# A change to a kernel

A Trainium2 kernel in raw Bass. Each change is traced through the code before it is run; then its result is given, and at the end why.

## The inputs

From the reference program:

~~~python
D_MODEL = 1024
BATCH = 1
SEQ = 512
DEPTH = 2
N_HEADS = 16
HEAD_DIM = 64
ATTN_WIDTH = N_HEADS * HEAD_DIM
DILATED_PATTERNS = ((128, 1), (512, 4), (2048, 16))
N_GROUPS = len(DILATED_PATTERNS)
FOX_Q_BLOCK = 128
ROT_DIM = HEAD_DIM // 4
ROPE_THETA = 500000.0
D_FF = -(-8 * D_MODEL // (3 * 256)) * 256
RMS_EPS = 1e-6
NEG_INF = -1e30
N_MIXERS = 2
N_A_LAYERS = (DEPTH + 1) // 2
N_B_LAYERS = DEPTH // 2
N_LRU = (DEPTH + 1) // 2
N_RET = DEPTH // 2
D_RNN = 3 * D_MODEL // 2
N_GATE_BLOCKS = 16
BLOCK_W = D_RNN // N_GATE_BLOCKS
CONV_W = 4
C_RG = 8.0
RET_HEADS = D_MODEL // 256
QK_HEAD = 256
V_HEAD = 2 * QK_HEAD
QK_DIM = RET_HEADS * QK_HEAD
V_DIM = RET_HEADS * V_HEAD
CHUNK = 128
ROPE_BASE = 10000.0
GN_EPS = 1e-5
_drawn_inputs = setup_inputs
def setup_inputs(seed=0):
    out = dict(first_inputs(seed))
    for name, value in second_inputs(seed + 1).items():
        if name != "x":
            out[name + "_2"] = value
    return out
def setup_inputs(seed=0):
    import zlib
    import numpy as np
    out = dict(_drawn_inputs(seed))
    spreads = {}
    factors = {'a_norm': 3.685, 'b_norm': 3.298, 'lru_b_a_2': 8.0, 'lru_b_x_2': 7.492}
    for name, (base, spread) in spreads.items():
        noise = np.random.default_rng([zlib.crc32(name.encode()), seed]).standard_normal(out[name].shape)
        drawn = base * np.exp(spread * noise) if base else spread * noise
        out[name] = __import__('jax').numpy.asarray(drawn.astype(out[name].dtype))
    for name, factor in factors.items():
        out[name] = (out[name] * factor).astype(out[name].dtype)
    return out
~~~

## The kernel

This version passes the check below. Parts that the changes do not touch are left out, as marked.

~~~python
from contextlib import ExitStack
import numpy as np
import concourse.bass as bass
from concourse import mybir
F32 = mybir.dt.float32
F32R = mybir.dt.float32r
ALU = mybir.AluOpType
ACT = mybir.ActivationFunctionType
AX = mybir.AxisListType
P = 128
T = 512
TB = T // P
D = 1024
DT = D // P
NH = 16
HD = 64
FT = 22
LT = 12
# ... lines 19 to 22 left out
RING = 5
UNIT = 8 * P
# ... lines 25 to 32 left out
VEC = {}
# ... lines 34 to 37 left out
    VEC[_name] = _n
    _n += _count
NVEC = _n
# ... lines 41 to 43 left out
GATE_BLOCKS = [(0, 0), (1, 0), (0, 1), (1, 1), (2, 1), (1, 2), (2, 2)]
def program(nc, ws, x, vec, cst, sel, turn_a, turn_r, decay, post1, out):
    with ExitStack() as ctx:
        def sem(name):
            return ctx.enter_context(nc.semaphore(name))
        top = [nc.sbuf_base + (-nc.sbuf_base) % 512]
# ... lines 50 to 62 left out
        WL = sb("WL", [P, RING, UNIT], F32R, at=ring_at)
        WH = sb("WH", [P, RING, UNIT], F32R)
        VC = sb("VC", [P, NVEC])
# ... lines 66 to 86 left out
        A_Q = a("A_Q", [P, 2, 4, T])
        keys_at = a.at
        A_K = a("A_K", [P, 2, 4, T])
# ... lines 90 to 143 left out
        gates = nc.dram_tensor("gates", (NH, T), F32, kind="Internal").ap()
        a = Arena()
        conv_at = a.at
        CH = a("CH", [P, LT, T], F32R)
        CL = a("CL", [P, LT, T], F32R)
# ... lines 149 to 151 left out
        L_R, L_I, L_A = [], [], []
# ... lines 153 to 184 left out
        PS = ctx.enter_context(nc.psum_tensor("PS", [P, 8, 512], F32))
        ident = CST[:, IDENT:IDENT + P]
        ones = CST[:, ONES:ONES + P]
        landed = [sem(f"landed{i}") for i in range(RING)]
        hi_ready = sem("hi_ready")
        lo_ready = sem("lo_ready")
        unit_used = sem("unit_used")
# ... lines 192 to 212 left out
        xr_ready, xc_ready, conv_step, ch_ready, cl_ready = (
            sem("xr_ready"), sem("xc_ready"), sem("conv_step"), sem("ch_ready"), sem("cl_ready"))
        lg_ready, lsg_ready, lgs_ready = sem("lg_ready"), sem("lsg_ready"), sem("lgs_ready")
        ls_step, ls_exp, ls_ready = sem("ls_step"), sem("ls_exp"), sem("ls_ready")
        sig_done, ae_done, q_done, sqrt_done, xs_done, ix_done, bt_done, h_done, y_done = (
            sem("sig_done"), sem("ae_done"), sem("q_done"), sem("sqrt_done"), sem("xs_done"), sem("ix_done"),
            sem("bt_done"), sem("h_done"), sem("y_done"))
# ... lines 220 to 280 left out
        first = [("merge", 0, t, j) for t in range(4) for j in range(3)]
# ... lines 282 to 285 left out
        def last(kind, *rest):
# ... lines 287 to 336 left out
        PROJECTED = [("q", 0, 0), ("q", 0, 1), ("f", 0, 0), ("k", 0, 0), ("k", 0, 1)] + [("v", 0, j) for j in range(4)]
# ... lines 338 to 391 left out
        z_step, gate_done, sq_gain, fin_done = sem("z_step"), sem("gate_done"), sem("sq_gain"), sem("fin_done")
# ... lines 393 to 437 left out
        def at_l(name, j, i):
            return U["L"] + L_ORDER.index((name, j, i))
# ... lines 440 to 442 left out
        block = ctx.enter_context(nc.Block())
        @block.sync
        def _(sp):
# ... lines 446 to 451 left out
            for u in range(UNITS):
# ... lines 453 to 457 left out
                if u >= RING:
                    sp.wait_ge(unit_used, u - RING + 1)
                parts = source(u)
                for i, part in enumerate(parts):
# ... lines 462 to 464 left out
                    sp.dma_start(slot, part).then_inc(landed[u % RING], 16)
# ... lines 466 to 472 left out
        def _(pe):
            def unit(u, kpair, hi, lo, bank, first, last, stationary, ready=None, free=None):
                s = u % RING
                pe.wait_ge(lo_ready, u + 1)
# ... lines 477 to 479 left out
                for kk, o in order:
# ... lines 481 to 485 left out
                    if stationary:
                        cols = slice(kk * T + o * P, kk * T + (o + 1) * P)
                        pairs = [(WH[:, s, cols], hi[:, k, :]), (WH[:, s, cols], lo[:, k, :]),
                                 (WL[:, s, cols], hi[:, k, :])]
                    else:
                        cols = slice(kk * T, (kk + 1) * T)
# ... lines 492 to 496 left out
                mm.then_inc(unit_used, 1)
# ... lines 498 to 528 left out
            def weight_rows(s, kk, o, hi, lo, k, bank, first, last):
                cols = slice(256 * kk + o * P, 256 * kk + (o + 1) * P)
# ... lines 531 to 533 left out
            def pair_unit(u, k0, hi, lo, bank, first, last, ready=None, every=2):
                pe.wait_ge(lo_ready, u + 1)
                for kk in range(4):
# ... lines 537 to 540 left out
                    if kk == 3:
                        mm.then_inc(unit_used, 1)
                    if kk % every == every - 1:
                        yield
            def value_unit(u, j, g, half, first, last):
                cols = WH[:, u % RING, :], WL[:, u % RING, :]
                for kk in range(2):
                    wh, wl = (c[:, kk * T:(kk + 1) * T] for c in cols)
                    for o in (2 * half, 2 * half + 1):
                        xh = token_block(XH[:, 2 * j + kk, :], g, o)
                        xl = token_block(XL[:, 2 * j + kk, :], g, o)
                        pe.matmul(PS[:, o, :], xh, wh, start=first and kk == 0, stop=False)
                        pe.matmul(PS[:, o, :], xh, wl, start=False, stop=False)
                        mm = pe.matmul(PS[:, o, :], xl, wh, start=False, stop=last and kk == 1)
                return mm
            def projected(m):
                u, g = U["A"] + 12 * m, A_BODIES[m][1]
                for n in range(4):
                    if m == 0 and n == 3:
                        pe.wait_ge(rb_var, 1)
                    elif m and n >= 2:
                        pe.wait_ge(rot_sh, 8 * m + 2 * n - 2)
                    elif m:
                        pe.wait_ge(v_ready, 4 * m - 2 + 2 * n)
                    elif n:
# ... lines 566 to 569 left out
                for j, half in ((0, 0), (1, 0), (0, 1), (1, 1), (2, 0), (2, 1), (3, 0), (3, 1)):
                    pe.wait_ge(lo_ready, u + 8 + j + 1)
                    if j == 0 and half:
                        pe.wait_ge(rot_sh, 8 * m + 8 if m else 4)
                    elif j == 0:
                        pe.wait_ge(rot_sh, 8 * m + 6 if m else 2)
                    mm = value_unit(u + 8 + j, j, g, half, j == 0, j == 3)
                    if half:
                        mm.then_inc(unit_used, 1)
                    elif j == 3:
                        mm.then_inc(v_half, 1)
                    yield
            def attend(e):
# ... lines 583 to 585 left out
                if kind == "scores":
# ... lines 587 to 591 left out
                    for qb, kbs, c in segs:
                        for h in range(2):
                            rows = slice(HD * h, HD * h + HD)
                            mm = pe.matmul(PS[:, bank + h, c:c + P * len(kbs)], A_Q[rows, m % 2, pair, qb * P:(qb + 1) * P],
                                           A_K[rows, m % 2, pair, kbs[0] * P:(kbs[-1] + 1) * P], start=True, stop=True)
                    mm.then_inc(front_done, 1)
                elif kind == "turned":
# ... lines 599 to 606 left out
                elif kind == "values":
# ... lines 608 to 614 left out
                    for qb, kbs, c in segs:
                        for j, kb in enumerate(kbs):
                            for h in range(2):
                                col = HD * (2 * pair + h)
                                mm = pe.matmul(PS[HD * h:HD * h + HD, O_BANK, qb * P:(qb + 1) * P],
                                               A_V[:, kb, col:col + HD], A_PT[:, h, c + j * P:c + (j + 1) * P],
                                               start=j == 0, stop=j == len(kbs) - 1)
                    mm.then_inc(pv_done, 1)
                elif kind == "weights":
# ... lines 624 to 630 left out
                elif kind == "turn":
# ... lines 632 to 635 left out
                elif kind == "merge" and ENTRIES[e][1]:
# ... lines 637 to 639 left out
                    pe.wait_ge(front_used, FRONT[ENTRIES.index(("turn", half))] + 1)
# ... lines 641 to 666 left out
            for q in range(4):
# ... lines 668 to 672 left out
                pe.wait_ge(lo_ready, u + 1)
                for kk in range(2):
                    k = 2 * (q % 2) + kk
                    x_ready(1)(4 + k)
                    for o in range(4):
                        cols = slice(kk * T + o * P, kk * T + (o + 1) * P)
# ... lines 679 to 681 left out
                        pe.matmul(bank, WH[:, u % RING, cols], A_YH[:, k, :], start=k == 0, stop=False)
                        pe.matmul(bank, WH[:, u % RING, cols], A_YL[:, k, :], start=False, stop=False)
                        mm = pe.matmul(bank, WL[:, u % RING, cols], A_YH[:, k, :], start=False, stop=k == 3)
                        if kk == 1 and o == 3:
                            mm.then_inc(unit_used, 1)
# ... lines 687 to 693 left out
            def swiglu(layer, v, s):
                f, dn = U[f"F{layer}"], U[f"D{layer}"]
                first = 4 * layer
                for j in range(11):
# ... lines 698 to 700 left out
                    group(f + 4 * j, 4, XH, XL, first if j % 2 == 0 else 4 - first, ready=x_ready(v),
                          between=None if j else {3: lambda: statistics(s, 7 - first)},
# ... lines 703 to 707 left out
                for d in range(2):
                    if d:
                        pe.wait_ge(u_ready, 11 * layer + 11)
                    group(dn + 11 * d, 11, HH, HL, first if d else 4 - first, ready=hidden)
# ... lines 712 to 719 left out
            pe.wait_ge(lo_ready, u + 3)
            pe.wait_ge(r_done, 19)
            s = (u + 2) % RING
            for k in range(DT):
                cols = slice(k * P, (k + 1) * P)
                pe.matmul(PS[:, 6, :], WH[:, s, cols], XH[:, k, :], start=k == 0, stop=False)
                pe.matmul(PS[:, 6, :], WH[:, s, cols], XL[:, k, :], start=False, stop=False)
                mm = pe.matmul(PS[:, 6, :], WL[:, s, cols], XH[:, k, :], start=False, stop=k == DT - 1)
            mm.then_inc(unit_used, 1)
# ... lines 729 to 737 left out
            def forget_values(half, banks, steps):
                first = U["BF"] + PROJECTED.index(("v", half, 0))
                for j in range(4):
                    u = first + j
                    pe.wait_ge(lo_ready, u + 1)
                    for pair in range(2):
                        if j == 0 and half:
                            pe.wait_ge(bq_ready, 10 + 2 * pair)
                        for kk in range(2):
                            k = 2 * j + kk
                            for o in (2 * pair, 2 * pair + 1):
                                bank = PS[:, banks[o], :]
                                xh, xl = XH[:, k, o * P:(o + 1) * P], XL[:, k, o * P:(o + 1) * P]
                                wh, wl = (w[:, u % RING, kk * T:(kk + 1) * T] for w in (WH, WL))
# ... lines 752 to 756 left out
                            if kk == 1 and pair == 1:
                                mm.then_inc(unit_used, 1)
# ... lines 759 to 763 left out
            for j, _ in enumerate(forget_values(0, (0, 1, 6, 7), False)):
# ... lines 765 to 770 left out
            def forget_projected():
                for i, (name, c, j) in enumerate(PROJECTED[9:]):
                    u = U["BF"] + 9 + i
                    if name == "v":
                        if j == 0:
                            yield from forget_values(1, (0, 1, 2, 3), True)
                        continue
# ... lines 778 to 782 left out
                    elif j == 0:
# ... lines 784 to 789 left out
                for d in range(2):
# ... lines 791 to 797 left out
                    pe.wait_ge(lo_ready, u + 3)
                    for i in range(2):
                        for kk in range(2):
                            ready(4 + kk)
                            for o in range(2):
                                cols = slice(kk * T + 256 * i + o * P, kk * T + 256 * i + (o + 1) * P)
                                hi, lo = B_OH[:, 4 + kk, :], B_OL[:, 4 + kk, :]
                                bank, s = PS[:, 2 * i + o, :], (u + 2) % RING
                                pe.matmul(bank, WH[:, s, cols], hi, start=False, stop=False)
                                pe.matmul(bank, WH[:, s, cols], lo, start=False, stop=False)
                                mm = pe.matmul(bank, WL[:, s, cols], hi, start=False, stop=kk == 1)
                            if kk == 1 and i == 1:
                                mm.then_inc(unit_used, 1)
                            elif kk == 1:
                                mm.then_inc(o_half, 1)
                            yield
            def forget(entry):
                kind, n = entry[0], entry[1]
                p, qb = divmod(n, 4)
                if kind == "scores":
# ... lines 818 to 823 left out
                    for h in range(2):
                        rows = slice(HD * h, HD * h + HD)
                        mm = pe.matmul(PS[:, S_BANK + h, 0:P * (qb + 1)], B_Q[rows, tile, qb * P:(qb + 1) * P],
                                       B_K[rows, tile, 0:P * (qb + 1)], start=True, stop=True)
                    mm.then_inc(s_done, 1)
                elif kind == "turned":
# ... lines 830 to 837 left out
                elif kind == "values":
# ... lines 839 to 843 left out
                    for j in range(qb + 1):
                        for h in range(2):
                            col = HD * (2 * (p % 4) + h)
                            mm = pe.matmul(PS[HD * h:HD * h + HD, O_BANK, qb * P:(qb + 1) * P],
                                           B_V[:, p // 4, j, col:col + HD], B_PT[:, h, j * P:(j + 1) * P],
# ... lines 849 to 871 left out
            def first_product(j):
                def free(o):
                    if j == 1 and o == 2:
                        pe.wait_ge(rb_var, 6)
                    if j == 2 and o == 0:
                        pe.wait_ge(xr_ready, 4)
                group(at_l("x", j, 0), 4, XH, XL, 4 * (j % 2), ready=None if j else x_ready(6),
                      between=None if j else {3: two_norms}, free=free)
            def gate_product(j, a, b):
                if a == 0:
                    if j:
                        pe.wait_ge(lg_ready, 4 * j)
                    else:
                        pe.wait_ge(xr_ready, 12)
                for i in range(a, b):
                    unit(at_l("g", j, i), i, XH, XL, 0, i == 0, i == 3, True)
            def block_products(j):
                pe.wait_ge(ch_ready, 3 * j + 3)
                pe.wait_ge(cl_ready, 3 * j + 3)
                if j:
# ... lines 892 to 914 stand in the diff
            gate_product(0, 0, 4)
            block_products(1)
            gate_product(1, 0, 2)
            block_products(2)
            gate_product(1, 2, 4)
            block_products(3)
            gate_product(2, 0, 4)
            pe.wait_ge(sig_done, 24)
            def recurrent(k):
                pe.wait_ge(ch_ready, LT + k + 1)
                pe.wait_ge(cl_ready, LT + k + 1)
            def by_tile(b, units, k0, hi, lo, bank, first, last):
                for i, u in enumerate(units):
                    if b == 0:
                        pe.wait_ge(lo_ready, u + 1)
                    for kk in range(2):
                        k = k0 + 2 * i + kk
                        xh, xl = stationary_x(hi, k, b), stationary_x(lo, k, b)
                        wh, wl = (w[:, u % RING, kk * T:(kk + 1) * T] for w in (WH, WL))
                        yield k
                        ends = last and i == len(units) - 1 and kk == 1
                        pe.matmul(PS[:, bank + b, :], xh, wh, start=first and i == 0 and kk == 0, stop=False)
                        pe.matmul(PS[:, bank + b, :], xh, wl, start=False, stop=False)
                        mm = pe.matmul(PS[:, bank + b, :], xl, wh, start=False, stop=ends)
                    if b == TB - 1:
                        mm.then_inc(unit_used, 1)
                    elif ends and hi is CH:
# ... lines 942 to 948 left out
            def gate_tile(b, units, k0, first, last):
                for k in by_tile(b, units, k0, XH, XL, 0, first, last):
                    pe.wait_ge(xt_hi, 8 * b + k + 1)
                    pe.wait_ge(xt_lo, 8 * b + k + 1)
            for j in range(4):
                unit(U["LO"] + j, j, CH, CL, 4, j == 0, False, False, recurrent)
            pe.wait_ge(lg_ready, 12)
            for j in range(3):
                unit(U["LO"] + 4 + j, j, CH, CL, 0, j == 0, False, False)
            for j in range(4, 6):
                unit(U["LO"] + 3 + j, j, CH, CL, 4, False, j == 5, False, recurrent)
            for b in range(TB):
                for _ in by_tile(b, [U["LO"] + 9 + i for i in range(3)], 6, CH, CL, 0, False, True):
# ... lines 962 to 986 left out
            def last_values(u, bank):
                s = u % RING
                pe.wait_ge(lo_ready, u + 1)
                for o in range(TB):
                    for kk in range(2):
                        xh, xl = stationary_x(XH, 6 + kk, o), stationary_x(XL, 6 + kk, o)
                        wh, wl = (w[:, s, kk * T:(kk + 1) * T] for w in (WH, WL))
# ... lines 994 to 998 left out
                mm.then_inc(unit_used, 1)
# ... lines 1000 to 1050 left out
            for b in range(TB):
                for j in range(4, 8):
                    u = U["RO"] + 8 + j
                    if b == 0:
                        pe.wait_ge(lo_ready, u + 1)
                    for kk in range(2):
                        yh, yl = (y[:, 2 * j + kk, b * P:(b + 1) * P] for y in (YH, YL))
                        wh, wl = (w[:, u % RING, kk * T:(kk + 1) * T] for w in (WH, WL))
# ... lines 1059 to 1062 left out
        @block.scalar
        def _(act):
            halved = [0]
            def split(end):
                for u in range(halved[0], min(end, UNITS)):
                    s = u % RING
                    act.wait_ge(landed[s], LANDED[u])
                    nc.scalar.activation(WH[:, s, :], WR[:, s, :], ACT.Copy).then_inc(hi_ready, 1)
                halved[0] = max(halved[0], end)
            def build_x(v, version, gain, before, ks=range(DT)):
                for k in ks:
                    act.wait_ge(r_done, 8 * version + k + 1)
                    if k == ks[0]:
                        act.wait_ge(unit_used, before)
                    nc.scalar.activation(XH[:, k, :], R[:, k, :], ACT.Copy,
                                         scale=VC[:, VEC[gain] + k:VEC[gain] + k + 1]).then_inc(x_hi, 1)
# ... lines 1079 to 1081 left out
            act.dma_start(VC[:, :], vec).then_inc(vec_in, 16)
            act.wait_ge(vec_in, 16)
            nc.scalar.activation(RB[:, T:T + 4], VC[:, 0:4], ACT.Copy).then_inc(act_warm, 1)
            def attend(e):
                if ENTRIES[e][0] == "scores":
                    _, m, i = ENTRIES[e]
                    pair, segs, n = item(m, i)
                    for h in range(2):
                        act.wait_ge(nm_ready, 2 * n + h + 1)
                        for qb, kbs, c in segs:
                            w = slice(c, c + P * len(kbs))
                            x = nc.scalar.activation(A_P[:, n % 2, h, w], A_P[:, n % 2, h, w], ACT.Exp,
                                                     bias=stat(m, 0, 2 * pair + h, qb),
                                                     accum_out=stat(m, 1, 2 * pair + h, qb))
                        x.then_inc(p_ready, 1)
                elif ENTRIES[e][0] == "turned" and ENTRIES[e][3] == 1:
# ... lines 1098 to 1104 left out
                elif ENTRIES[e][0] == "values" and ENTRIES[e][1] == 5:
# ... lines 1106 to 1112 left out
                elif ENTRIES[e][0] == "weights":
                    act.wait_ge(w_diff, 2 * ENTRIES[e][1] + 2)
                    nc.scalar.activation(A_W, A_W, ACT.Exp).then_inc(w_exp, 1)
                elif ENTRIES[e] == ("turn", 0):
# ... lines 1117 to 1120 left out
                elif ENTRIES[e][0] == "fetch":
# ... lines 1122 to 1128 left out
                    for h in range(2):
                        act.dma_start(A_WB[k % 3][HD * h:HD * h + HD, :],
                                      weight_rows_out[row + h, :].partition_broadcast(HD)).then_inc(row_in[k % 3], 16)
                elif ENTRIES[e][0] == "turn":
                    act.wait_ge(front_done, FRONT[e] + 1)
                    nc.scalar.activation(A_WH[:, :], PS[:, BANK[e], :], ACT.Copy).then_inc(st_hi, 1)
                elif ENTRIES[e][0] == "low":
# ... lines 1136 to 1138 left out
            def x_high(ks):
                for k in ks:
                    act.wait_ge(x_turned, k + 1)
                    nc.scalar.activation(XH[:, k, :], PS[:, 2 + k % 6, :], ACT.Copy,
                                         scale=VC[:, VEC["a_norm"] + k:VEC["a_norm"] + k + 1]).then_inc(x_hi, 1)
# ... lines 1144 to 1163 left out
            for m in range(6):
                u = U["A"] + 12 * m
                for i in range(24):
# ... lines 1167 to 1178 left out
                    if i >= 22:
# ... lines 1180 to 1184 left out
                        else:
                            act.wait_ge(unit_used, u + 12)
# ... lines 1187 to 1189 left out
                    if m == 5 and i == 22:
                        act.wait_ge(unit_used, u + 10)
# ... lines 1192 to 1195 left out
            for i in range(24):
                split(ao + (i // 4 if i < 16 else i // 2 - 4) + 4)
                if i == 5:
                    act.wait_ge(qk_ready, 48)
                    for g in range(3):
                        nc.scalar.activation(A_SEL[:, g, :].rearrange("p (h j) -> p h j", h=8),
                                             CST[:, IDENT + 32 * g:IDENT + 32 * g + 8].unsqueeze(2)
                                             .to_broadcast([P, 8, HD]), ACT.Copy).then_inc(sel_ready, 1)
# ... lines 1204 to 1208 left out
            def swiglu(layer, s):
# ... lines 1210 to 1212 left out
                for j in range(11):
# ... lines 1214 to 1218 left out
                    nc.scalar.activation(F_S[:, :, :], F_G[:, :, :], ACT.Sigmoid).then_inc(sg_ready, 1)
# ... lines 1220 to 1235 left out
            act.dma_start(gates, B_NC[:, :]).then_inc(gate_out, 16)
            split(bf + 11)
            def gate(p):
                act.dma_start(B_CB[:, 2 * (p % 2):2 * (p % 2) + 2, :], gates[2 * p:2 * p + 2, :].partition_broadcast(P))\
# ... lines 1240 to 1243 left out
            def forget_values(half, banks, pair):
# ... lines 1245 to 1247 left out
                else:
                    act.wait_ge(unit_used, bf + PROJECTED.index(("v", half, 3)) + 1)
                for o in (2 * pair, 2 * pair + 1):
                    nc.scalar.activation(B_V[:, half, o, :], PS[:, banks[o], :], ACT.Copy, scale=rstd_col(0, o))\
                        .then_inc(v_ready, 1)
            def forget(entry):
                kind, n = entry[0], entry[1]
                p, qb = divmod(n, 4)
                if kind == "scores":
                    for h in range(2):
                        act.wait_ge(nm_ready, B_FROM + 2 * n + h + 1)
                        tile = B_P[:, n % 3, h, 0:P * (qb + 1)]
                        nc.scalar.activation(tile, tile, ACT.Exp, bias=B_NM[:, n % 3, h:h + 1],
                                             accum_out=B_DEN[:, n % 3, h:h + 1]).then_inc(p_ready, 1)
                elif kind == "gate":
                    gate(n)
                elif kind == "turned" and entry[2] == 1:
# ... lines 1265 to 1269 left out
                elif kind == "values" and qb == 3:
# ... lines 1271 to 1287 left out
            for k in range(DT):
# ... lines 1289 to 1291 left out
                if k == 0:
                    act.wait_ge(unit_used, U["F1"] + 44)
                nc.scalar.activation(XH[:, k, :], R[:, k, :], ACT.Copy, scale=GV[:, 1, k:k + 1]).then_inc(x_hi, 1)
                if k % 4 == 3:
                    for n in range(k - 3, k + 1):
                        if n >= 4:
                            act.wait_ge(sq_sum, 28 + 2 * max(n - 4, 1))
                        c = VEC["final"] + n
                        nc.scalar.activation(L_SG[:, n % 4, :], R[:, n, :], ACT.Square, scale=VC[:, c:c + 1])\
                            .then_inc(sq_gain, 1)
            split(U["L"] + 8)
            act.wait_ge(rb_var, 6)
            nc.scalar.activation(RB[:, 0:T], RB[:, 0:T], ACT.Sqrt).then_inc(rb_std, 1)
            nc.scalar.activation(L_X[:, 0, :], L_X[:, 0, :], ACT.Sqrt).then_inc(rb_std, 1)
            act.wait_ge(ls_step, 1)
            nc.scalar.activation(L_S[:, 1, :], L_S[:, 0, :], ACT.Exp, scale=-1.0).then_inc(ls_exp, 1)
            def last_tap(c):
                act.wait_ge(xr_ready, c + 1)
                if c >= 4:
                    act.wait_ge(cl_ready, c - 3)
                nc.scalar.activation(L_XC[:, c % 4, :], L_XR[:, c % 4, 3:T + 3], ACT.Identity,
                                     scale=VC[:, VEC["conv3"] + c:VEC["conv3"] + c + 1],
                                     bias=VC[:, VEC["conv_b"] + c:VEC["conv_b"] + c + 1]).then_inc(xc_ready, 1)
            def conv_high(c):
# ... lines 1316 to 1337 stand in the diff
                r, a = L_R[j % 2], L_A[j % 2]
                for o in range(3):
                    c = 3 * j + o
                    nc.scalar.activation(a[:, o, :], r[:, o, :], ACT.Exp, scale=L_S[:, 5, c:c + 1]).then_inc(ae_done, 1)
                act.wait_ge(ae_done, 6 * j + 3)
                for o in range(3):
                    c = 3 * j + o
                    nc.scalar.activation(r[:, o, :], r[:, o, :], ACT.Tanh, scale=L_S[:, 7, c:c + 1]).then_inc(ae_done, 1)
            def decay_squares(j):
                act.wait_ge(ae_done, 6 * j + 3)
                act.wait_ge(ix_done, j + 1)
                nc.scalar.activation(L_W[:, 3 * j:3 * j + 3, :], L_A[j % 2][:, :, :], ACT.Square).then_inc(e_done, 1)
            def energy_root(j):
                tiles = L_W[:, 3 * j:3 * j + 3, :]
                act.wait_ge(q_done, j + 1)
                nc.scalar.activation(tiles, tiles, ACT.Sqrt).then_inc(sqrt_done, 1)
            def out_sigmoids(j):
                for o in range(4):
# ... lines 1356 to 1358 left out
                    nc.scalar.activation(L_SG[:, o, :], L_G[:, o, :], ACT.Sigmoid).then_inc(lsg_ready, 1)
            def recurrent_high(j):
                act.wait_ge(y_done, j + 1)
                for c in range(4 * j, 4 * j + 4):
                    nc.scalar.activation(CH[:, c, :], L_W[:, c, :], ACT.Copy).then_inc(ch_ready, 1)
# ... lines 1364 to 1368 left out
                    split(u + 4 * j + 9 + o)
                    conv_high(4 * j + o)
            split(u + 17)
            last_tap(8)
            gate_sigmoids(0, 0, 2)
            last_tap(9)
            gate_sigmoids(0, 2, 3)
            last_tap(10)
            gate_sigmoids(0, 3, 4)
            last_tap(11)
            split(u + 18)
            conv_high(8)
            gate_sigmoids(0, 4, 6)
            conv_high(9)
            decays(0)
            conv_high(10)
            conv_high(11)
            decay_squares(0)
            split(u + 19)
            energy_root(0)
            gate_sigmoids(1, 0, 3)
            split(u + 21)
            gate_sigmoids(1, 3, 6)
            split(u + 22)
            out_sigmoids(0)
            split(u + 24)
            decays(1)
            decay_squares(1)
            split(u + 25)
            energy_root(1)
            gate_sigmoids(2, 0, 3)
            split(u + 26)
            gate_sigmoids(2, 3, 6)
            split(u + 28)
            decays(2)
            recurrent_high(0)
            decay_squares(2)
            split(u + 29)
            gate_sigmoids(3)
            out_sigmoids(1)
# ... lines 1409 to 1421 left out
            act.wait_ge(unit_used, U["LO"] + 9)
# ... lines 1423 to 1428 left out
            def mixed_normal(b):
                if b < TB - 1:
                    act.wait_ge(lo_done, b + 1)
                else:
                    act.wait_ge(unit_used, U["LO"] + 12)
# ... lines 1434 to 1444 left out
            def tile_high(b):
                for k in range(DT):
                    act.wait_ge(lo_added, 8 * b + k + 1)
                    c = VEC["pre1"] + k
                    nc.scalar.activation(XH[:, k, b * P:(b + 1) * P], R[:, k, b * P:(b + 1) * P], ACT.Copy,
                                         scale=VC[:, c:c + 1]).then_inc(xt_hi, 1)
# ... lines 1451 to 1479 left out
            for h in range(RH):
# ... lines 1481 to 1486 left out
                if h:
                    outputs_high(h - 1)
                    split(u + 12)
                    act.wait_ge(unit_used, u + 8)
# ... lines 1491 to 1496 left out
                for b in range(TB):
# ... lines 1498 to 1501 left out
                    nc.scalar.activation(R_SG[:, b % 2, :], PS[:, gates_at + b, :], ACT.Sigmoid,
# ... lines 1503 to 1506 left out
                for b in range(TB):
                    if b < TB - 1:
                        act.wait_ge(rv_done, 3 * h + b + 1)
                    else:
                        act.wait_ge(unit_used, u + 12)
# ... lines 1512 to 1518 left out
                for b in range(TB):
                    if 4 * h + b >= 2:
                        act.wait_ge(ry_ready, 4 * h + b - 1)
                    nc.scalar.activation(R_SG[:, b % 2, :], PS[:, own + b, :], ACT.Identity,
                                         scale=R_ST[:, 12 + b:13 + b], bias=R_ST[:, 16 + b:17 + b])\
# ... lines 1524 to 1529 left out
            for d in range(2):
                if d == 0:
                    act.wait_ge(unit_used, U["RO"] + 8)
# ... lines 1533 to 1543 left out
        @block.gpsimd
        def _(pool):
            def squares(s, src, ready, i=None, before=None):
                i = s if i is None else i
                before = 8 * i if before is None else before
                for k in range(DT):
                    ready(k)
                    if k == 0:
# ... lines 1552 to 1554 left out
                        continue
# ... lines 1556 to 1586 left out
            def rotate(m, n):
                r, g = 8 * m + n, A_BODIES[m][1]
                dst = by_step((A_Q if n < 4 else A_K)[:, m % 2, n % 4, :], g)
# ... lines 1590 to 1593 left out
                nc.gpsimd.tensor_tensor(dst, dst, steps_of(A_SH[:, r % 2, :], g), ALU.add).then_inc(qk_ready, 1)
# ... lines 1595 to 1624 left out
            for g in range(B_STEPS):
                for entry in B_SPOT.get(g, ()):
# ... lines 1627 to 1634 left out
                    elif entry[0] == "mask":
# ... lines 1636 to 1665 left out
        @block.vector
        def _(dve):
            tt, stt, ts = nc.vector.tensor_tensor, nc.vector.scalar_tensor_tensor, nc.vector.tensor_scalar
            lowered = [0]
            def split(end):
                for u in range(lowered[0], min(end, UNITS)):
                    s = u % RING
                    dve.wait_ge(hi_ready, u + 1)
                    tt(WL[:, s, :], WR[:, s, :], WH[:, s, :].bitcast(F32), ALU.subtract).then_inc(lo_ready, 1)
                lowered[0] = max(lowered[0], end)
            def x_low(v, gain, k):
                dve.wait_ge(x_hi, 8 * v + k + 1)
                dve.wait_ge(r_done, 8 * VERSION[v] + k + 1)
                stt(XL[:, k, :], R[:, k, :], VC[:, VEC[gain] + k:VEC[gain] + k + 1], XH[:, k, :].bitcast(F32),
# ... lines 1680 to 1691 left out
            def add_out(v, gain, end, unit_step, late=False, banks=(0, 4)):
                for d in range(2):
# ... lines 1694 to 1697 left out
                    dve.wait_ge(unit_used, end[d])
                    for k in range(4 * d, 4 * d + 4):
                        r_inc(tt(R[:, k, :], R[:, k, :], PS[:, banks[d] + k % 4, :], ALU.add))
# ... lines 1701 to 1707 left out
            final, pre0 = VC[:, VEC["final"]:VEC["final"] + DT], VC[:, VEC["pre0"]:VEC["pre0"] + DT]
            tt(GV[:, 0, :], final, final, ALU.mult).then_inc(gv_ready, 1)
            tt(GV[:, 1, :], final, pre0, ALU.mult).then_inc(gv_ready, 1)
            for k in range(DT):
                dve.wait_ge(x_hi, k + 1)
                c = VEC["a_norm"] + k
                stt(XL[:, k, :], PS[:, 2 + k % 6, :], VC[:, c:c + 1], XH[:, k, :].bitcast(F32), ALU.mult, ALU.subtract)\
# ... lines 1715 to 1733 left out
            def weigh(half):
# ... lines 1735 to 1741 left out
                if half:
                    dve.wait_ge(front_done, FRONT[ENTRIES.index(("weights", 1))] + 1)
# ... lines 1744 to 1761 left out
            def attend(e):
                kind, bank = ENTRIES[e][0], BANK[e]
                if kind == "scores":
# ... lines 1765 to 1768 left out
                    blocks = slice(segs[0][0], segs[-1][0] + 1)
# ... lines 1770 to 1837 left out
            def turn(m, n):
                r = 8 * m + n
                dve.wait_ge(unit_used, U["A"] + 12 * m + 2 * (n // 2) + 2)
# ... lines 1841 to 1844 left out
                dst = by_step((A_Q if n < 4 else A_K)[:, m % 2, n % 4, :], g)
                tt(dst, steps_of(tile, g), steps_of(A_COS[:, :], g), ALU.mult).then_inc(rot_a, 1)
# ... lines 1847 to 1878 left out
            for i in range(24):
# ... lines 1880 to 1884 left out
                if i % 4 == 3 and i < 16:
                    q = i // 4
                    dve.wait_ge(unit_used, ao + q + 1)
# ... lines 1888 to 1896 left out
            for d in range(2):
                split(ao + 8 + 2 * d + 2)
                dve.wait_ge(unit_used, ao + 6 + 2 * d)
# ... lines 1900 to 1904 left out
            def swiglu(layer, s):
                f, dn = U[f"F{layer}"], U[f"D{layer}"]
                first = 4 * layer
# ... lines 1908 to 1911 left out
                def low(j):
                    dve.wait_ge(hh_ready, 11 * layer + j + 1)
                    tt(HL[:, 2 * j:2 * j + 2, :], F_U[:, :, :], HH[:, 2 * j:2 * j + 2, :].bitcast(F32),
                       ALU.subtract).then_inc(hl_ready, 1)
                for j in range(11):
# ... lines 1917 to 1923 left out
                    dve.wait_ge(unit_used, u + 4)
# ... lines 1925 to 1938 left out
            def scaled(name, c, i):
                first = bf + PROJECTED.index((name, c, 1)) + 1
                dve.wait_ge(unit_used, first)
# ... lines 1942 to 1944 left out
            dve.wait_ge(unit_used, bf + 3)
# ... lines 1946 to 1949 left out
            ts(B_Z[:, :], B_Z[:, :], VC[0:NH, VEC["b_f"]:VEC["b_f"] + 1], None, ALU.add).then_inc(lf_step, 1)
# ... lines 1951 to 2023 left out
            for g in range(B_STEPS):
# ... lines 2025 to 2029 left out
                if g in (73, 75, 85, 87):
                    q = (g - 73) // 12 * 2 + (g - 73) // 2 % 2
                    if q % 2:
                        dve.wait_ge(unit_used, bo + 3 * (q // 2) + 3)
# ... lines 2034 to 2038 left out
            for d in range(2):
                split(bo + 8 + 2 * d + 2)
                dve.wait_ge(unit_used, bo + 7 + d)
# ... lines 2042 to 2052 left out
            for d in range(2):
                split(dn + (26 if d else 15))
                dve.wait_ge(unit_used, dn + 11 * (d + 1))
# ... lines 2056 to 2093 left out
            def first_inputs(j):
                dve.wait_ge(unit_used, at_l("x", j, 3) + 1)
# ... lines 2096 to 2109 left out
            def conv_low(c):
                dve.wait_ge(ch_ready, c + 1)
                tt(CL[:, c, :], L_XC[:, c % 4, :], CH[:, c, :].bitcast(F32), ALU.subtract).then_inc(cl_ready, 1)
            def out_inputs(j):
                dve.wait_ge(unit_used, at_l("g", j, 3) + 1)
# ... lines 2115 to 2118 left out
            def gated_inputs(j):
                tiles, i = slice(3 * j, 3 * j + 3), L_I[j % 2]
                dve.wait_ge(unit_used, at_l("gates", j, 1) + 1)
                dve.wait_ge(cl_ready, 3 * j + 3)
                tt(L_W[:, tiles, :], CH[:, tiles, :].bitcast(F32), CL[:, tiles, :].bitcast(F32), ALU.add).then_inc(xs_done, 1)
                dve.wait_ge(xs_done, j + 1)
                dve.wait_ge(sig_done, 6 * j + 6)
                tt(i[:, :, :], i[:, :, :], L_W[:, tiles, :], ALU.mult).then_inc(ix_done, 1)
            def energy(j):
# ... lines 2128 to 2130 left out
                stt(tiles, tiles, 1.0, L_R[j % 2][:, :, :], ALU.add, ALU.mult).then_inc(q_done, 1)
            def recur(j):
# ... lines 2133 to 2136 left out
                for o in range(3):
                    nc.vector.tensor_tensor_scan(L_H[:, 3 * j + o, :], a[:, o, :], b[:, o, :], 0.0, ALU.mult, ALU.add)\
                        .then_inc(h_done, 1)
            def outputs(j):
                tiles = slice(4 * j, 4 * j + 4)
                dve.wait_ge(h_done, 4 * j + 4)
                dve.wait_ge(lgs_ready, 4 * j + 4)
                tt(L_W[:, tiles, :], L_H[:, tiles, :], L_G[:, :, :], ALU.mult).then_inc(y_done, 1)
            def outputs_lows(j):
                for c in range(4 * j, 4 * j + 4):
                    dve.wait_ge(ch_ready, LT + c + 1)
                    tt(CL[:, c, :], L_W[:, c, :], CH[:, c, :].bitcast(F32), ALU.subtract).then_inc(cl_ready, 1)
# ... lines 2149 to 2206 left out
            def mixed_added(b):
                cols = slice(b * P, (b + 1) * P)
# ... lines 2209 to 2211 left out
                for k in range(DT):
                    c = VEC["post0"] + k
                    stt(R[:, k, cols], PS[:, b + 4 * (k // 4), (k % 4) * P:(k % 4 + 1) * P], VC[:, c:c + 1],
                        R[:, k, cols], ALU.mult, ALU.add).then_inc(lo_added, 1)
            def tile_low(b):
                cols = slice(b * P, (b + 1) * P)
# ... lines 2218 to 2268 left out
            for h in range(RH):
# ... lines 2270 to 2285 left out
                if h:
# ... lines 2287 to 2289 left out
                    dve.wait_ge(unit_used, u + 4)
# ... lines 2291 to 2293 left out
                else:
# ... lines 2295 to 2297 left out
                    dve.wait_ge(unit_used, u + 8)
# ... lines 2299 to 2383 left out
def units(w):
    k, n = w.shape
    return w.reshape(k // 256, 2, P, n // 512, 512).transpose(3, 0, 2, 1, 4).reshape(-1, P, UNIT)
def kernel(**inputs):
# ... lines 2388 to 2400 left out
    gates = np.zeros((4, 2, P, UNIT), f32)
    for j in range(4):
        for which, name in enumerate(("lru_w_a_2", "lru_w_x_2")):
# ... lines 2404 to 2443 left out
~~~

## The check

Each version is built for the chip and then run in the instruction-level simulator with its race detector on. The run must end, and the outputs must be finite and agree with the reference within bounds. A version can fail by a data race, a semaphore race, a deadlock, NaN or inf, wrong values, a read of memory that it has not written, or a refusal by the build. The simulator fills memory that was never written with NaN and refuses most reads of bytes that still belong to an earlier tile. The race detector takes semaphore waits and drains, with what follows from them, as order. Queue order serves between TensorE's matmuls and transposes, except in the row-tile case below; on another engine it does not order a compute instruction's write after an earlier compute instruction's read, whatever the distance. It also counts as data races, when nothing orders them, two engines on one PSUM bank and 32-partition quadrant, reads included; two matmuls from different row tiles of one tiling mode into one bank and quadrant; and two Pool instructions in which different Q7 cores both read or both write the same 16 partitions, the cores being counted from each operand's start partition. A wait on an engine's compute instruction covers its earlier compute instructions. Most reads of SBUF or PSUM bytes last written under another tensor's name are refused, padding included.

## Change 1, to the kernel above

~~~diff
--- before.py
+++ after.py
@@ -892,23 +892,42 @@
                     pe.wait_ge(sig_done, 6 * j)
                 else:
                     pe.wait_ge(xr_ready, 8)
-                for which in range(2):
-                    u = at_l("gates", j, which)
-                    s = u % RING
-                    pe.wait_ge(lo_ready, u + 1)
-                    for o in range(3):
-                        q = 3 * which + o
-                        if q >= 4:
-                            pe.wait_ge(sig_done, 6 * j + q - 3)
-                        blocks = [(n, i) for n, (i, oo) in enumerate(GATE_BLOCKS) if oo == o]
-                        for n, i in blocks:
-                            cols = slice(n * P, (n + 1) * P)
-                            b = PS[:, 4 + q % 4, :]
-                            pe.matmul(b, WH[:, s, cols], CH[:, 3 * j + i, :], start=n == blocks[0][0], stop=False)
-                            pe.matmul(b, WH[:, s, cols], CL[:, 3 * j + i, :], start=False, stop=False)
-                            mm = pe.matmul(b, WL[:, s, cols], CH[:, 3 * j + i, :], start=False,
-                                           stop=n == blocks[-1][0])
-                        mm.then_inc(unit_used if o == 2 else gate_done, 1)
+                units = [at_l("gates", j, which) for which in range(2)]
+                UPPER, LOWER = slice(0, HD), slice(HD, P)
+                banks = {(0, 0): 4, (0, 2): 5, (0, 1): 6, (1, 1): 7, (1, 0): 4, (1, 2): 5}
+                def partial(which, block, rows, first, last):
+                    (i, o), s = GATE_BLOCKS[block], units[which] % RING
+                    cols, b = slice(block * P, (block + 1) * P), PS[:, banks[which, o], :]
+                    weights, inputs = (WH, WH, WL), (CH, CL, CH)
+                    return [lambda n=n: pe.matmul(b, weights[n][rows, s, cols], inputs[n][rows, 3 * j + i, :],
+                                                  start=first and n == 0, stop=last and n == 2) for n in range(3)]
+                def whole(which, o):
+                    block = GATE_BLOCKS.index((o, o))
+                    for one in partial(which, block, slice(0, P), True, False):
+                        mm = one()
+                    return mm
+                def side_by_side(upper, lower, last):
+                    for top, low in zip(partial(*upper, UPPER, False, last[0]), partial(*lower, LOWER, False, last[1])):
+                        top()
+                        mm = low()
+                    return mm
+                to_0, to_2 = GATE_BLOCKS.index((1, 0)), GATE_BLOCKS.index((1, 2))
+                from_2, from_0 = GATE_BLOCKS.index((2, 1)), GATE_BLOCKS.index((0, 1))
+                pe.wait_ge(lo_ready, units[0] + 1)
+                whole(0, 0)
+                whole(0, 2)
+                whole(0, 1)
+                pe.wait_ge(lo_ready, units[1] + 1)
+                whole(1, 1)
+                side_by_side((0, from_2), (1, from_0), (False, False)).then_inc(gate_done, 1)
+                side_by_side((0, to_0), (0, to_2), (True, True)).then_inc(gate_done, 1)
+                pe.wait_ge(gate_done, 2 * j + 1)
+                side_by_side((1, from_2), (0, from_0), (True, True)).then_inc(unit_used, 1)
+                pe.wait_ge(sig_done, 6 * j + 1)
+                whole(1, 0)
+                pe.wait_ge(sig_done, 6 * j + 2)
+                whole(1, 2)
+                side_by_side((1, to_0), (1, to_2), (True, True)).then_inc(unit_used, 1)
             for j in range(3):
                 first_product(j)
             block_products(0)
@@ -1316,22 +1335,23 @@
                 act.wait_ge(conv_step, 3 * c + 3)
                 nc.scalar.activation(CH[:, c, :], L_XC[:, c % 4, :], ACT.Copy).then_inc(ch_ready, 1)
             def gate_sigmoids(j, first=0, last=6):
-                for which, (dst, bias) in enumerate(((L_R[j % 2], "b_a"), (L_I[j % 2], "b_x"))):
-                    for o in range(3):
-                        q = 3 * which + o
-                        if not first <= q < last:
-                            continue
-                        if o == 2:
-                            act.wait_ge(unit_used, at_l("gates", j, which) + 1)
-                        else:
-                            act.wait_ge(gate_done, 4 * j + 2 * which + o + 1)
-                        if j == 1 and q == 0:
-                            act.wait_ge(cl_ready, LT)
-                        if j >= 2 and q == 0:
-                            act.wait_ge(h_done, 3 * (j - 1))
-                        c = VEC[bias] + 3 * j + o
-                        nc.scalar.activation(dst[:, o, :], PS[:, 4 + q % 4, :], ACT.Sigmoid, bias=VC[:, c:c + 1])\
-                            .then_inc(sig_done, 1)
+                r, i = (L_R[j % 2], "b_a"), (L_I[j % 2], "b_x")
+                for q, ((dst, bias), o, bank) in enumerate(((r, 0, 4), (r, 2, 5), (r, 1, 6), (i, 1, 7), (i, 0, 4), (i, 2, 5))):
+                    if not first <= q < last:
+                        continue
+                    if q == 0:
+                        act.wait_ge(gate_done, 2 * j + 2)
+                    elif q == 2:
+                        act.wait_ge(unit_used, at_l("gates", j, 0) + 1)
+                    elif q == 4:
+                        act.wait_ge(unit_used, at_l("gates", j, 1) + 1)
+                    if j == 1 and q == 0:
+                        act.wait_ge(cl_ready, LT)
+                    if j >= 2 and q == 0:
+                        act.wait_ge(h_done, 3 * (j - 1))
+                    c = VEC[bias] + 3 * j + o
+                    nc.scalar.activation(dst[:, o, :], PS[:, bank, :], ACT.Sigmoid, bias=VC[:, c:c + 1])\
+                        .then_inc(sig_done, 1)
             def decays(j):
                 act.wait_ge(ls_ready, 2)
                 act.wait_ge(sig_done, 6 * j + 3)
~~~

### Trace

1. The diff, hunk by hunk.
   - PE `block_products(j)`: the loop over `which` and `o` becomes three-matmul groups `whole` (K=128) and paired half-height groups `side_by_side` (K=64, partitions 0-63 and 64-127). Banks are 4-7 through `banks`. Semaphores are `lo_ready`, `gate_done` (now 2 per j), `sig_done` and `unit_used`.
   - ACT `gate_sigmoids`: the order is now (r,0,bank 4), (r,2,5), (r,1,6), (i,1,7), (i,0,4), (i,2,5), with waits on `gate_done` 2j+2 and on `unit_used` for each of the two units.
   - The calls to `gate_sigmoids` and `split` are unchanged.

2. Do the half-height blocks drop non-zero weights? BLOCK_W is 1536/16 = 96, so three tiles (384) hold four blocks.
   - (1,0): block 1 is rows 96-191, and its part in tile 1 is partitions 0-63, UPPER.
   - (0,1): tile 0 partitions 96-127, LOWER.
   - (2,1): block 2 is rows 192-287, and its part in tile 2 is partitions 0-31, UPPER.
   - (1,2): tile 1 partitions 64-127, LOWER.

   The calls use to_0 and from_2 as upper, and to_2 and from_0 as lower. The halves match, and the arithmetic covers every (i,o).

3. Are the accumulation flags sound? Bank 4 starts in `whole(0, 0)` and stops in (0,to_0). Bank 5 starts in `whole(0, 2)` and stops in (0,to_2). Bank 6 is started by `whole(0, 1)`, added to by (0,from_2) and stopped by (0,from_0). Bank 7 is started by `whole(1, 1)`, added to by (1,from_0) and stopped by (1,from_2). Banks 4 and 5 then repeat for which=1. Each bank has one open group at a time, so the PSUM page of the Trainium skill on first_mm clearing gives no trouble.

4. Do two row tiles meet in one bank? Pair 1 puts upper in bank 6 and lower in bank 7. Pair 2 puts upper in 4 and lower in 5. Pair 3 puts upper in 7 and lower in 6, the reverse of pair 1. Between them stands `pe.wait_ge(gate_done, 2 * j + 1)`, and pair 1 raises the count from 2j to 2j+1 on its last matmul. For j=0 that is 1, for j=1 it is 3, for j=3 it is 7. The final pair is upper 4 and lower 5, the same tiles as pair 2. At the next j, `sig_done` 6j covers all earlier gate matmuls. The bank hazard closes.

5. Does ACT read a bank while PE writes it?
   - q=0 and q=1 read banks 4 and 5 after gate_done 2j+2, which is pair 2's end.
   - q=2 reads bank 6 after the first `unit_used`, which is pair 3's end. q=3 reads bank 7 under the same wait.
   - PE rewrites bank 4 after sig_done 6j+1 and bank 5 after 6j+2.
   - q=4 and q=5 wait for the second `unit_used`.

   The bias and destination follow `o`. r is finished after three sigmoids, so `decays`' wait on 6j+3 still covers all of r. These accesses are ordered.

6. Which unit numbers do the gates have? `unit_used` is a count, so units are released in PE order. Three `first_product` calls take L+0..11. `block_products(0)` takes L+12, 13. `gate_product(0, 0, 4)` takes L+14..17. `block_products(1)` takes L+18, 19. `gate_product(1, 0, 2)` takes 20, 21, and `block_products(2)` takes 22, 23. Then come 24, 25 for the rest of gate 1 and 26, 27 for `block_products(3)`. The L_ORDER line is left out, but this count-based release fixes the order.

7. The new waits pull both units forward: `gate_done` rises for the first time only after `pe.wait_ge(lo_ready, units[1] + 1)`. Before the change, the first two `gate_done` increments of a j needed only unit 0. Does ACT always split unit 1 before it sits in q=0's wait?
   - `split(end)` produces `hi_ready` for the units up to end-1.
   - DVE waits `hi_ready, u + 1` before it raises `lo_ready`.

8. j=0: ACT runs `split(u + 17)` before `gate_sigmoids(0, 0, 2)`. With u = U["L"] (its assignment is left out, but `split(U["L"] + 8)` is followed by `split(u + 4 * j + 9 + o)`, which continues that count), unit L+13 is already high. Unit L+16 needs unit_used L+12, which the x units supply. PE reaches gate_done 2, ACT does q=0 and q=1, and pair 3 releases L+12. `split(u + 18)` then lands L+17 after unit_used L+13. This trip goes through.

9. j=1: the ACT lines are `split(u + 19)`, `energy_root(0)`, `gate_sigmoids(1, 0, 3)`, `split(u + 21)`.
   - `split(u + 19)` ends with unit L+18, so hi_ready reaches L+19.
   - `energy_root(0)`, printed whole, contains no split.
   - `gate_sigmoids(1, 0, 3)` at q=0 waits for `gate_done` 4.
   - On PE, `block_products(1)` issues whole(0,0), whole(0,2) and whole(0,1) from L+18, then waits lo_ready for L+19+1 = L+20.
   - gate_done is still 2, because both increments of this j come after that wait.
   - lo_ready L+20 comes from DVE after hi_ready L+20, and only ACT's `split(u + 21)` raises that, behind the blocked sigmoid.

   This is a cycle: ACT waits for gate_done 4, PE waits for lo_ready L+20, DVE waits for hi_ready L+20, and ACT is the one to raise it. No other instruction raises hi_ready for L+19. The old code passed here because q=0..2 needed unit L+18 alone, exactly what `split(u + 19)` supplied.

10. The remaining trips: j=2 uses L+22, 23 with `split(u + 25)` ahead of it. j=3 uses L+26, 27 with `split(u + 29)` ahead. Neither has the gap, so j=1 is the only one.

11. Weighing: the halves, flags, banks and read order all close. The j=1 cycle does not depend on timing, since it follows from each queue's program order. It rests on u being U["L"] in the ACT code, which the printed split counts support. The forecast is a stall in `block_products(1)` before any output is completed.

Verdict before the run: it deadlocks (chance of passing: 6 in 100).

### Result

The version deadlocked.

~~~text
DeadlockException: Deadlock detected!
simulate(): machine quiescent with 63 timeline(s) still parked — deadlock:
  core 0 I-10612: parked on SemWait { wait: SyncWait { sync_type: semaphore, id: 106, ant_name: Some("lo_ready"), wait_mode: sem_ge_imm, wait_value: Some(265), wait_reg: None }, receive_overhead_ns: 29 }
  core 0 I-106
~~~

## Trying a fix

Step 9 found this. The visible wait, `lo_ready` 265, is likely its L+20 with `U["L"]` 245; the message is cut in its second entry. The repair must raise `hi_ready` for L+19 before `gate_sigmoids(1, 0, 3)`, but after `energy_root(0)`, keeping DVE's existing progress.

~~~diff
--- before.py
+++ after.py
@@ -1407,4 +1407,5 @@
             split(u + 19)
             energy_root(0)
+            split(u + 20)
             gate_sigmoids(1, 0, 3)
             split(u + 21)
~~~

The added split needs only `unit_used` L+15, from the first unit of `gate_product(0, 0, 4)`, which PE runs before `block_products(1)`. The slot is therefore free without any sigmoid of j=1. DVE's left-out order is a small risk: it must lower L+19 before waiting on later ACT work. Later trips already split both gate units. A race or wrong value hidden behind the deadlock remains possible, but the bank waits and block halves check out. Chance of passing: 86 in 100.

The patched version passed the check.

The run confirms that the deadlock is gone and that no fault was hidden behind it in the simulator; the patched version was not run on a chip. The patch cures the fault and keeps the paired half-height matmuls. "but after `energy_root(0)`" is stricter than the printed lines show: that function waits only for `q_done`, and a split ahead of it was not tried. The order of DVE's splits stayed a guess at left-out lines.

## Why change 1 failed

The deciding rule comes from the code, from each engine's program order and its semaphore counts: a conversion that a signal depends on may not stand behind the wait for that signal on the same engine. Before the change, q=0 to 2 needed only unit L+18, which `split(u + 19)` supplied. A chip would hang too; the Trainium skill's page on debugging hangs names unsatisfiable semaphore waits as a cause.

The trace in hindsight. The forecast was right. Step 9 decided it, prepared by step 7. The message prints only one link of its cycle, the wait for `lo_ready`; the patch, which moves only the conversion of L+19 ahead of the sigmoids, bears out the rest. Steps 8 and 9 rested on a left-out assignment, u being U["L"], and step 6 on the left-out order of the units. The patched version, with the split placed exactly between `energy_root(0)` and the sigmoids, makes both likely right. It also passed with the half-height matmuls, banks and reads unchanged, which settles in the simulator the questions of steps 2 to 5, and the j=2 and j=3 trips of step 10.

To carry over. When matmuls are reordered so that a group's first completion signal comes after a second weight unit is needed, check for every call that, where the engine waiting on that signal also converts the second unit, the conversion stands ahead of the wait in its queue.
